# A change to a kernel

A Trainium2 kernel in Tile for eight cores. Each change is traced through the code before it is run; then its result is given, and at the end why.

## The inputs

From the reference program:

~~~python
D_MODEL = 2048
BATCH = 1
SEQ = 256
DEPTH = 1
MEM_LEN = 256
CHUNK = 64
EPS = 1e-6
GLA_HEADS = 4
GLA_DK = D_MODEL // 16
GLA_DV = D_MODEL // 8
GLA_QK = GLA_HEADS * GLA_DK
GLA_V = GLA_HEADS * GLA_DV
GLA_RANK = 16
GLA_TAU = 16.0
GDN_HEADS = 8
GDN_DK = D_MODEL // 16
GDN_DV = D_MODEL // 16
GDN_QK = GDN_HEADS * GDN_DK
GDN_V = GDN_HEADS * GDN_DV
CONV_W = 4
XA_HEADS = 4
XA_DH = D_MODEL // 8
XA_W = XA_HEADS * XA_DH
N_BRANCH = 3
D_FF = ((8 * D_MODEL // 3 + 255) // 256) * 256
IN_SIZES = (GLA_QK, GLA_QK, GLA_V, GLA_RANK, GLA_V,
            2 * GDN_QK + GDN_V, GDN_HEADS, GDN_HEADS, GDN_V,
            XA_W, N_BRANCH * D_MODEL)
W_IN_COLS = sum(IN_SIZES)
kernel_name = "hybrid_gla_gdn_memxattn_macaron"
~~~

## The kernel

This version passes the check below. Parts that the changes do not touch are left out, as marked.

~~~python
import ml_dtypes
import numpy as np
import concourse.bass as bass
from concourse import mybir
BF = mybir.dt.bfloat16
F32 = mybir.dt.float32
OP = mybir.AluOpType
AF = mybir.ActivationFunctionType
AX = mybir.AxisListType
GROUPS = [list(range(8))]
D = 2048
EPS = 1e-6
# ... lines 13 to 28 left out
def _constants():
    i = np.arange(128)
    j, f = i[:, None], i[None, :]
    eye = (j == f)
# ... lines 33 to 36 left out
    mats = [
        eye,
# ... lines 39 to 46 left out
        (j % 16) == (np.arange(240)[None, :] - 112),
    ]
    return np.concatenate([np.asarray(m, np.float32) for m in mats], axis=1).astype(ml_dtypes.bfloat16)
def kernel(tc, ins, outs):
# ... lines 51 to 63 stand in the diff
        def __getattr__(self, op):
            f = getattr(self.eng, op)
            def call(*a, **k):
                o = k["out"] if "out" in k else a[0]
                return issue(self.name, self.fixed + self.rate * size(o), lambda: f(*a, **k))
            return call
    PE = nc.tensor
    DVE = Engine("DVE", nc.vector, 0.07, 0.0009)
    ACT = Engine("ACT", nc.scalar, 0.12, 0.00085)
    def tt(o, a, b, op, eng=None):
        return (eng or DVE).tensor_tensor(out=o, in0=a, in1=b, op=op)
    def ts(o, a, s1, s2, op0, op1=None, eng=None):
        if op1 is None:
            return (eng or DVE).tensor_scalar(out=o, in0=a, scalar1=s1, scalar2=None, op0=op0)
        return (eng or DVE).tensor_scalar(out=o, in0=a, scalar1=s1, scalar2=s2, op0=op0, op1=op1)
    def stt(o, a, s, b, op0, op1):
        return DVE.scalar_tensor_tensor(out=o, in0=a, scalar=s, in1=b, op0=op0, op1=op1)
    tab = {"load": None, "acts": []}
    def order(after, before):
        tc.add_manual_dep(
            after.ins, before.ins.name,
# ... lines 85 to 91 left out
    def act(o, a, f, **kw):
        def go():
            r = nc.scalar.activation(out=o, in_=a, func=f, **kw)
            if f in (AF.Exp, AF.Ln, AF.Silu):
                order(r, tab["load"])
                tab["acts"].append(r)
            return r
        return issue("ACT", (0.22 if "accum_out" in kw else 0.12) + 0.00085 * size(o), go)
    def mm(o, l, r, start=True, stop=True):
        return issue("PE", max(0.21 if r.dtype == F32 else 0.03, size(r) * 0.000514 * (4 if r.dtype == F32 else 1)),
                     lambda: PE.matmul(o, lhsT=l, rhs=r, start=start, stop=stop))
    def transpose(o, a, e):
        return issue("PE", max(0.03, size(o) * 0.000514), lambda: PE.transpose(o, a, e))
# ... lines 105 to 120 left out
    pools = [
        tc.sbuf_pool(name="sb", bufs=1),
        tc.psum_pool(name="ps", bufs=1),
    ]
    sb = pools[0].__enter__()
    psp = pools[1].__enter__()
    def T(name, shape, dt=BF, tag=None, **kw):
        return sb.tile(shape, dt, name=name, tag=tag or name, **kw)
    turn = {}
    def bank(shape, dt, which):
# ... lines 131 to 133 left out
        return psp.tile(shape, dt, name="ps", tag="b%d" % b)
    def acc(shape, dt=F32, which="01"):
        return bank(shape, dt, which)
    def small(shape, dt=F32, which="67"):
        return bank(shape, dt, which)
    order_pe = tc.manual_schedule(engines={mybir.EngineType.PE, mybir.EngineType.Activation, mybir.EngineType.DVE})
# ... lines 140 to 146 stand in the diff
    loads, landed = [], {"n": 0, "t": 1.5}
    def arrive(name):
        while name not in done:
            what, cost, slot = loads[landed["n"]]
            landed["n"] += 1
            landed["t"] = max([landed["t"]] + [done[m] for m in slot if m in done]) + cost
            done[what] = landed["t"] + 0.5
        return done[name]
    def wdma(o, i, cost=None, name=None, slot=()):
        d = SP.dma_start(out=o, in_=i)
        n = int(np.prod(o.shape)) * 2 * (1 if cost is None else cost)
        if pace["on"]:
            left = pace["on"] - n
            for e, m in reversed(wd):
                if left < m:
                    tc.add_manual_dep(
                        d.ins, e.ins.name,
# ... lines 164 to 167 left out
        wd.append((d, n))
        if name is not None:
            loads.append((name, n / 0.31e6, slot))
        return d
# ... lines 172 to 179 stand in the diff
        for t in range(2):
            wdma(xt[t][:, c * 512:(c + 1) * 512], ins["x"][0, t * 128:(t + 1) * 128, c * 512:(c + 1) * 512])
    NC_ = 9 * 128 + 240
    cst = T("cst", [128, NC_])
    cdram = nc.inline_tensor(_constants(), name="cmats")
    nc.scalar.dma_start(out=cst[:, 0:128], in_=cdram[:, 0:128])
    vrow = T("vrow", [32, 128])
# ... lines 187 to 211 stand in the diff
            if before is not None:
                before(kt)
            wdma(wgu[kt // 4][:, kt % 4], w[0, kt * 128:(kt + 1) * 128, :].rearrange("p (g c) -> p g c", g=2)[:, :, bass.ds(ps_ * FC, FC)],
                 None, "%s%d" % (name, kt), (("pd1", "pd1", "pr1", "pr1")[kt // 4],))
        return wgu
    wgu = load_gu(ins["w_ffn1_gu"], "wgu", load_x)
    def load_dn(w, name):
        t = [T("%s%d" % (name, n), [128, 2, D], tag="N%d" % n) for n in (0, 2, 1)]
        for k in (0, 1, 2, 3, 4, 5):
            r = 64 if k == 5 else 128
            wdma(t[k // 2][0:r, k % 2, :], w[0, k * 128:k * 128 + r, :], None, name + str(k), ("gu%d" % (0, 2, 1)[k // 2],))
        return lambda k: t[k // 2][:, k % 2, :]
    wdn = load_dn(ins["w_ffn1_down"], "wdn")
    pace["on"] = WINDOW
    loads.clear()
    memt = [None, None]
    eye, upper, ones = (cst[:, 128 * n:128 * n + 128] for n in range(3))
# ... lines 229 to 234 left out
    transpose(pt[:, 0:32], vrow[:], eye[0:32, 0:32])
# ... lines 236 to 238 left out
    xw = T("xw", [128, 16, 256], tag="A8")
    def transposed(g, dst, src, gains, which="67"):
        p = small([128, 4, 256], BF, which)
        for d in range(4):
# ... lines 243 to 254 stand in the diff
        for t in range(2):
# ... lines 256 to 262 stand in the diff
                else:
                    DVE.tensor_tensor_reduce(out=j, in0=x, in1=x, scale=1.0, scalar=0.0, op0=OP.mult, op1=OP.add,
                                             accum_out=part[:, t, c:c + 1])
        yield
    parts = {}
    def row_stats(name, row, which):
        col = T(name + "c", [128, 2], F32)
        DVE.tensor_reduce(out=col[:], in_=parts[name][:], axis=AX.X, op=OP.add)
        rsqrt(col[:], col[:], scale=1.0 / D)
        cb = [T("cb%d" % t, [128, 128], F32) for t in range(2)]
        for t in range(2):
            ts(cb[t][:], onesf, col[:, t:t + 1], None, OP.mult)
        yield 1
        p = small([128, 256], F32, which)
        for t in range(2):
            mm(p[:, t * 128:(t + 1) * 128], cb[t][:], eyef)
# ... lines 279 to 289 stand in the diff
            self.acc = [bank([128, 2, n], F32, "%d" % m) for m in range(5)] + [None]
            self.rhs, self.t0, self.n, self.tail, self.wtail = rhs, t0, n, tail, None
        def step(self, m, kt):
            for g in range(2 if m < 5 else 1):
                w = wg(kt, m, g) if m < 5 else self.wtail(kt)
                mm(self.acc[m][:, g, :], w, self.rhs(kt), start=kt == 0 and g == 0,
# ... lines 296 to 300 left out
        def last(self, kts, rB=None):
            for m in (0, 1, 5, 2, 3, 4):
                if m == 5:
                    self.acc[5] = bank([128, 1, self.n], F32, self.tail)
# ... lines 305 to 309 left out
        def gate(self, m, c, rB):
            n = c.stop - c.start
            o = slice(self.t0 + c.start, self.t0 + c.stop)
            g = T("gs", [128, 256], F32, bufs=2)[:, 0:n]
            u = T("us", [128, 256], BF, tag="sq", bufs=2)[:, 0:n] if rB is not None and m < 5 else None
            r = 128 if m < 5 else 64
            pg = self.acc[m][:, 0, c]
            if rB is not None:
                tt(g, pg, rB[:, o], OP.mult)
                act(g[0:r], g[0:r], AF.Silu)
                if m < 5:
                    tt(u, self.acc[m][:, 1, c], rB[:, o], OP.mult)
            else:
                sigmoid(g[0:r], pg[0:r], [r, n], tmp=g[0:r])
                tt(g[0:r], g[0:r], pg[0:r], OP.mult)
            if m == 5:
                up = g[64:128] if rB is not None else pg[64:128]
                tt(actT[0][0:64, m, o], g[0:64], up, OP.mult)
            else:
                tt(actT[0][:, m, o], g, u if rB is not None else self.acc[m][:, 1, c], OP.mult)
    def down(h, wk, banks):
        ps = [bank([128, 512], F32, b) for b in banks]
        for k in (0, 1, 5, 2, 3, 4):
            r = 64 if k == 5 else 128
            for b in range(4):
                mm(ps[b][:], actT[0][0:r, k, h * 128:(h + 1) * 128], wk(k)[0:r, b * 512:(b + 1) * 512],
                   start=k == 0, stop=k == 4)
                if k == 4:
                    copy_out(h, b, ps[b])
            yield
        mark("dn%dc" % h)
        swap(h)
    def down_blocks(h, wk, banks):
        for b in range(4):
            p = bank([128, 512], F32, banks)
            for k in (0, 1, 2, 3, 4, 5):
                r = 64 if k == 5 else 128
                mm(p[:], actT[0][0:r, k, h * 128:(h + 1) * 128], wk(k)[0:r, b * 512:(b + 1) * 512], start=k == 0, stop=k == 5)
# ... lines 348 to 351 left out
    free_at = {"PE": 0.0, "DVE": 1.3, "ACT": 1.3, "X": 0.0}
    def hop(a, b):
        if a == b:
            return {"PE": 0.0, "ACT": 0.15}.get(a, 0.06)
        return 0.27 if b == "PE" else 0.2 if a == "PE" else 0.14
    class Task:
        def __init__(self, name, gen, need=(), loose=False):
            self.bonus = 0.4 if name in ("p0", "p1", "q0", "q1", "f0", "f1") else 0.2 if name in ("m0", "m1", "a0", "d0") else 0.0
            self.name, self.gen, self.need, self.loose = name, gen, need, loose
            self.buf, self.last, self.eng, self.pe, self.over = [], 0.0, "PE", 0.0, False
        def fetch(self):
            while not self.buf and not self.over:
# ... lines 364 to 367 left out
                self.last = max([self.last] + [done[n] for n in self.need])
                self.need = ()
                rec["buf"] = self.buf
                try:
                    w = next(self.gen)
                    if isinstance(w, tuple):
                        self.buf.append(("need", 0.0, w))
                    elif w:
                        self.buf.append(("join", 0.0, None))
                except StopIteration:
                    self.over = True
                    self.buf.append(("end", 0.0, None))
                rec["buf"] = None
            while self.buf and self.buf[0][0] in ("join", "need", "at"):
                k, _, w = self.buf.pop(0)
                if k == "need":
                    self.need = w
                elif k == "at":
                    self.pe = max(self.pe, arrive(w))
                    if not self.loose:
                        self.last = max(self.last, arrive(w))
                elif self.loose:
                    self.pe = max(self.pe, self.last + 0.27)
                if not self.buf:
                    return self.fetch()
# ... lines 393 to 399 stand in the diff
            if self.loose and e == "PE":
                t = self.pe
            return t if e == "X" else max(t, free_at[e])
# ... lines 403 to 408 stand in the diff
            if e == "mark":
                done[fn] = self.last
                return True
            fn()
            self.last, self.eng = t + cost, e
            if e == "PE":
                self.pe = self.last
            if e != "X":
                free_at[e] = self.last
            return True
    class Fill:
        bonus = 0.0
        def __init__(self, name, *parts):
            self.name, self.gen, self.main, self.over = name, seq(*parts), [], False
            self.pe, self.ends, self.npe, self.accs, self.gate = 0.0, [0.0], 0, [0], None
            self.side = Side(self)
        def fetch(self):
            pass
        def pull(self):
            w, sd = self.gate, self.side
# ... lines 429 to 432 left out
            elif isinstance(w, str):
                back = 1 if w == "acc" else 3
                self.main.append(("bar", 0, self.accs[-back] if len(self.accs) >= back else 0))
                self.accs.append(sd.total)
            elif w:
                self.main.append(("bar", 0, sd.total))
            rec["buf"] = raw = []
# ... lines 440 to 443 left out
            rec["buf"] = None
            for e in raw:
                if e[0] in ("PE", "at"):
                    self.main.append(e)
                    self.npe += e[0] == "PE"
                else:
                    sd.buf.append(e + (self.npe,))
                    sd.total += 1
            return True
        def start(self):
            while True:
# ... lines 455 to 459 left out
                if e == "PE":
                    return max(self.pe, free_at["PE"])
                if e == "at":
                    self.pe = max(self.pe, arrive(w))
                elif self.side.count < w:
                    return 1e9
                else:
                    self.pe = max(self.pe, self.side.times[w] + 0.27)
                self.main.pop(0)
        def emit(self):
            t = self.start()
            _, cost, fn = self.main.pop(0)
            fn()
            self.pe = free_at["PE"] = t + cost
            self.ends.append(self.pe)
# ... lines 475 to 477 left out
    class Side:
        bonus = 0.0
        def __init__(self, fill):
            self.name, self.fill, self.buf, self.count, self.total, self.last, self.eng = fill.name, fill, [], 0, 0, 0.0, None
            self.times, self.landed = [0.0], 0.0
        def fetch(self):
            pass
        def start(self):
# ... lines 486 to 491 stand in the diff
            if e == "X":
                return t
            return max(self.last + hop(self.eng, e), self.fill.ends[n] + 0.2, free_at[e])
        def emit(self):
            t = self.start()
            e, cost, fn, _ = self.buf.pop(0)
            self.count += 1
            if e == "mark":
                done[fn] = t
            else:
                fn()
# ... lines 503 to 510 stand in the diff
            return self.fill.finished() and not self.buf
    def schedule(tasks):
        while tasks:
            for t in tasks:
                t.fetch()
            tasks = [t for t in tasks if isinstance(t, Task) or not t.finished()]
# ... lines 517 to 521 left out
            t = tasks[next(n for n, w in enumerate(when) if w <= first + 0.01)]
            if not t.emit():
                tasks.remove(t)
    def mark(name):
        if rec["buf"] is not None:
            rec["buf"].append(("mark", 0.0, name))
    def after(name):
        if rec["buf"] is not None:
            rec["buf"].append(("at", 0.0, name))
    def seq(*parts):
        for name, gen, need in parts:
            if need:
                yield tuple(need)
            yield from gen
            mark(name)
# ... lines 537 to 544 left out
    def exchange(dst, src, mode, pat, h, cost=3.3):
        def go():
            with tc.collective(replica_groups=GROUPS, shared_outs=[dst], sems=1, stream="s%d" % h) as cc:
                (r,) = cc.sems
                inc = cc.remote_dma_broadcast_einops(dst, src, remote_sem=r, **{mode: pat})
                cc.wait_inc(r, inc, acquire=[dst])
# ... lines 551 to 560 stand in the diff
    uu = [[T("u%d_%d" % (s, h), [128, 8, 256], tag="u%d" % h) for h in range(2)] for s in range(2)]
    def u_k(u, kt):
        return u[:].rearrange("p r (b g t) -> p r b g t", b=2, g=8)[:, :, kt % 2, kt // 2, :]
    def sumsq(st, col, src, between=None):
        sq = T("sq", [128, 256], BF, bufs=2)
        ss = T("ss", [128, 1], F32, bufs=4)
# ... lines 567 to 570 left out
        r = T("rr", [128, 1], F32, bufs=4)
        rsqrt(r[:], st[:, col:col + 1])
        return r
    def post(h, wpost, res, hnew, p, st, late=None):
# ... lines 575 to 580 left out
        yw = T("yw", [128, 256], F32, bufs=2)
        r = sumsq(st, 0, y, lambda: tt(yw[:], y, wpost, OP.mult))
        stt(hnew, yw[:], r[:], res, OP.mult, OP.add)
        yield
    def prenorm(h, hcur, wpre, dst, st, which):
        hw = T("yw", [128, 256], F32, bufs=2)
        r = sumsq(st, 1, hcur, lambda: tt(hw[:], hcur, wpre, OP.mult))
        ub = T("sq", [128, 256], BF, bufs=2)
# ... lines 589 to 591 left out
        for b in range(2):
            transpose(pt[:, b * 128:(b + 1) * 128], ub[:, b * 128:(b + 1) * 128], eye)
        DVE.tensor_copy(usnd[h][:], pt[:])
        exchange(dst[:], usnd[h][:], "repeat", "R p f -> S p R f", h)
    def post_pre(h, wpost, res, hnew, wpre, dst, which, stat):
        p = bank([128, 258], F32, which)
        st = bank([128, 2], F32, stat) if stat else p[:, 256:258]
        yield from post(h, wpost, res, hnew[:], p, st)
        yield 1.6
        yield from prenorm(h, hnew[:], wpre, dst, st, which)
    h1 = [T("h1_%d" % h, [128, 256], F32) for h in range(2)]
    h2 = [T("h2_%d" % h, [128, 256], F32) for h in range(2)]
    gu = Gu(lambda kt: xw[:, kt, :], 0, 256, "5")
    for kt in range(9):
        if kt in (0, 1, 3, 5):
            transposed((kt + 1) // 2, xw, xt, pre1)
        gu.outer((kt,))
    f32c = T("f32c", [128, 4, 128], F32)
    DVE.tensor_copy(f32c[:, 0, :], eye)
# ... lines 611 to 625 stand in the diff
    p2 = small([128, 128], BF)
    transpose(p2[:, 0:16], v2[:], eye[0:16, 0:16])
    v2c = T("v2c", [128, 16], F32)
    DVE.tensor_copy(v2c[:], p2[:, 0:16])
    blr, glan, gdnn = v2c[:, 12:13], v2c[:, 13:14], v2c[:, 14:15]
    ts(v2c[:, 13:15], v2c[:, 13:15], SQ, None, OP.mult)
    dg = T("dg", [128, 12, 128])
    for n in range(12):
# ... lines 634 to 640 stand in the diff
    step(dn, 6)
    wmem = T("wmem", [128, 16, 256], tag="M")
    memt = [T("memt%d" % t, [128, D], tag="xt%d" % t) for t in range(2)]
    for t in range(2):
        wdma(memt[t][:], ins["mem"][0, t * 128:(t + 1) * 128, :])
    for k in range(0, 16, 8):
        wdma(wmem[:, k:k + 8, :], ins["w_mem_kv"][0].rearrange("(k p) c -> p k c", p=128)[:, k:k + 8, :])
# ... lines 648 to 675 stand in the diff
        DVE.tensor_copy(mvT[:].rearrange("p b m -> p (b m)"), kvall[:, bass.ds(pv // 2 + 4, 1), :].rearrange("p a f -> p (a f)"))
        p = small([128, 2, 256], BF, "3")
        for b in range(2):
            for m in range(2):
                transpose(p[:, m, b * 128:(b + 1) * 128], mvT[:, b, m * 128:(m + 1) * 128], eye)
        DVE.tensor_copy(mv[:], p[:])
        yield
    win = ins["w_in"][0].rearrange("(k p) c -> p k c", p=128)
    def wcols(t, j, off, n, name):
        for k in range(0, 16, 4):
            wdma(t[:, j, k:k + 4, :], win[:, k:k + 4, bass.ds(off, n)], 256 // n, name if k == 0 else name + str(k))
        return t[:, j]
    hs = ps_ // 2
# ... lines 689 to 692 left out
    w_dk = wcols(pr[0], 0, ps_ * 128 + 4112, 128, "dk")
    w_dq = wcols(pr[0], 1, ps_ * 128 + 3088, 128, "dq")
    w_dv = wcols(pr[1], 0, ps_ * 128 + 5136, 128, "dv")
    w_lk = wcols(pr[1], 1, hs * 128 + 512, 128, "lk")
    w_lq = wcols(pr[2], 0, hs * 128, 128, "lq")
    w_lv = wcols(T("w_lv", [128, 1, 16, 256], tag="g3"), 0, hs * 256 + 1024, 256, "lv")
    w_xq = wcols(T("w_xq", [128, 1, 16, 256]), 0, hs * 256 + 7200, 256, "xq")
    w_z = wcols(pr[2], 1, ps_ * 128 + 6176, 128, "z")
    w_r = wcols(T("w_r", [128, 1, 16, 128]), 0, ps_ * 128 + 2064, 128, "r")
    wgate = [wcols(T("wgate%d" % b, [128, 1, 16, 256], tag="N%d" % b), 0, ps_ * 256 + 8224 + 2048 * b, 256, "gate%d" % b)
             for b in (0, 2, 1)]
    ea = T("ea", [128, 1], F32)
    act(ea[:], gsc[:, 0:1], AF.Exp)
    xr = T("xr", [128, 3, 3 + 256])
    DVE.memset(xr[:, :, 0:3], 0.0)
# ... lines 708 to 711 left out
    def W(name, shape, dt=F32, bufs=1, tag=None):
        return WW(0, name, shape, dt, bufs, tag)
    scr = [T("scr%d" % n, [128, w], BF, tag=t) for n, (t, w) in enumerate((("snd1", 2048), ("rcv1", 2048), ("A8", 4096)))]
    free = [[t, 0, w] for t, w in zip(scr, (2048, 2048, 2560))]
# ... lines 716 to 725 left out
    def carve(shape, dt):
        n = int(np.prod(shape[1:]))
        words = n * (2 if dt is F32 else 1)
        f = next(f for f in free if f[1] + words <= f[2])
# ... lines 730 to 736 left out
    def WW(h, name, shape, dt=F32, bufs=1, tag=None):
        if h == 0:
            return T(name, shape, dt, bufs=bufs, tag=tag)
# ... lines 740 to 745 left out
        if len(ring[1]) < bufs:
            ring[1].append(carve(shape, dt))
        ring[0] += 1
        return ring[1][(ring[0] - 1) % bufs]
    def bh(ap, n):
        return ap.unsqueeze(1).broadcast_to([128, n, ap.shape[1]])
# ... lines 752 to 761 left out
    class Half:
# ... lines 763 to 766 left out
        def feat(self, name, w, o, c0=0, n=128):
            for kt in range(16):
                if kt % 4 == 0:
                    after(name + (str(kt) if kt and name != "sm" else ""))
# ... lines 771 to 777 stand in the diff
        smf = W("smf", [32, 128], F32)
# ... lines 779 to 802 stand in the diff
        yield from s.feat("lq", w_lq, p[:, 0, :])
        s.lqk = W("lqk", [128, 2, 128], BF, bufs=2)
        ACT.copy(s.lqk[:], p[:])
        yield "acc"
        p = acc([128, 2, 128])
        for b in range(2):
            yield from s.feat("lv", w_lv, p[:, b, :], 128 * b)
# ... lines 810 to 827 stand in the diff
                if kt % 4 == 0:
                    after("xq" + (str(kt) if kt else ""))
                mm(p[:, b, :], w_xq[:, kt, b * 128:(b + 1) * 128],
                   u_k(us, kt), start=kt == 0, stop=kt == 15)
                if kt % 4 == 3:
# ... lines 833 to 838 stand in the diff
        yield from s.feat("z", w_z, p[:, 0, :])
        yield from s.feat("r", w_r, p[:, 1, :])
        e = W("zre", [128, 2, 128], BF)
        sigmoid(e[:], p[:], [128, 2, 128], tmp=sgf())
        s.zz = W("zz", [128, 2, 128], BF, bufs=2)
        stt(s.zz[:, 0, :], p[:, 0, :], gdnn, e[:, 0, :], OP.mult, OP.mult)
        stt(s.zz[:, 1, :], p[:, 1, :], glan, e[:, 1, :], OP.mult, OP.mult)
    def gates(h, s):
        s.sg = {}
        for n, b in enumerate((0, 2, 1)):
            yield "acc"
            p = acc([128, 2, 128])
# ... lines 851 to 857 left out
            g = W("sg%d" % b, [128, 2, 128], BF, bufs=2)
            sigmoid(g[:], p[:], [128, 2, 128], tmp=sgf())
            s.sg[b] = g
            if h == 1:
                mark("gu%d" % b)
    def sgf():
        return T("sgf", [128, 2, 128], F32, bufs=2, tag="gs")[:]
    def dec(h, s):
        W = lambda *a, **k: WW(h, *a, **k)
        sm = lambda shape, dt=F32: bank(shape, dt, ("45", "67")[h])
        yield 0.7
        ba = W("ba", [128, 2])
        DVE.tensor_copy(ba[:].unsqueeze(2), s.smt[:, 16:32].rearrange("p (b a) -> p b a", b=2)[:, :, bass.ds(pv, 1)])
        s.bet = bet = W("bet", [128, 1])
        l = W("gl1", [128, 1])
        act(l[:], ba[:, 1:2], AF.Abs, bias=dtc[:])
        act(l[:], l[:], AF.Exp, scale=-1.0)
        act(l[:], l[:], AF.Ln, bias=1.0)
        mx = W("gmx", [128, 1])
        ts(mx[:], ba[:, 1:2], dtc[:], 0.0, OP.add, OP.max)
        gn = W("gn", [128, 1])
        stt(gn[:], l[:], mx[:], ea[:], OP.add, OP.mult)
        gb = W("gb", [128, 2, 128])
        ts(gb[:, 0, :], onesf, gn[:], None, OP.mult)
        sigmoid(bet[:], ba[:, 0:1], [128, 1], W)
        ts(gb[:, 1, :], onesf, bet[:], None, OP.mult)
        yield 2.6
        pg = sm([128, 3, 128])
        mm(pg[:, 0, :], gb[:, 0, :], upperf)
        mm(pg[:, 2, 0:1], upperf, gn[:])
        mm(pg[:, 1, :], gb[:, 1, :], eyef)
        s.G = G = W("Gcol", [128, 2])
        DVE.tensor_copy(G[:, 0:1], pg[:, 2, 0:1])
        ts(G[:, 1:2], pg[:, 0, 127:128], -1.0, None, OP.mult)
        Xf = W("Xf", [128, 384], tag="sgt")[:, 0:256].rearrange("p (a b) -> p a b", a=2)
        s.X = X = W("X", [128, 2, 128], BF)
        ts(Xf[:, 0, :], pg[:, 0, :], G[:, 0:1], 0.0, OP.subtract, OP.max)
        ts(Xf[:, 1, :], pg[:, 0, :], G[:, 0:1], 0.0, OP.subtract, OP.min)
        act(X[:, 0, :], Xf[:, 0, :], AF.Exp, scale=-1.0)
        act(X[:, 1, :], Xf[:, 1, :], AF.Exp)
        tt(X[:, 0, :], X[:, 0, :], upper, OP.mult)
        tt(X[:, 1, :], X[:, 1, :], nb16l, OP.mult)
        s.Xb = Xb = W("Xb", [128, 128], BF)
        tt(Xb[:], X[:, 0, :], pg[:, 1, :], OP.mult)
        if h == 1:
            s.eg = eg = W("eg", [128, 128], BF)
            act(eg[:], pg[:, 0, :], AF.Exp, scale=-1.0)
    def gdn(h, s):
        W = lambda *a, **k: WW(h, *a, **k)
# ... lines 907 to 910 left out
        for n in (1, 0, 2):
            for w in range(4):
                x = xr[:, n, h * 128 + w:h * 128 + w + 128]
# ... lines 914 to 921 left out
        tt(sil[:], cps[:], e[:], OP.mult)
# ... lines 923 to 927 left out
        rs = W("crs", [128, 2, 128], BF)
        rsqrt(rs[:], p[:], tmp=W("rtmp", [128, 384], tag="sgt")[:, 0:256].rearrange("p (a b) -> p a b", a=2))
        qk = W("qk", [128, 2, 128], BF)
        tt(qk[:], sil[:, 0:2, :], rs[:], OP.mult)
        qT, kT = qk[:, 0, :], qk[:, 1, :]
        yield 1.3
        pk = sm([128, 2, 128])
        mm(pk[:], kT, qk[:])
# ... lines 936 to 938 left out
        tt(ar[:], pk[:, 1, :], Xb[:], OP.mult)
        L = W("L", [128, 5, 128], BF)
        stt(L[:, 0, :], pk[:, 1, :], bet[:], X[:, 1, :], OP.mult, OP.mult)
        tt(L[:, 1:5, :], bh(ar[:], 4), mstack, OP.mult)
        TT = W("TT0", [128, 2, 128], BF, bufs=4, tag="TT")
        tt(TT[:], L[:, 0:2, :], bh(eye, 2), OP.add)
        at = W("at", [128, 128], BF)
        tt(at[:], pk[:, 0, :], X[:, 0, :], OP.mult)
        def update(TT, P, n):
# ... lines 948 to 951 left out
            T2 = W("TT%d" % n, [128, 2, 128], BF, bufs=4, tag="TT")
            tt(T2[:], TT[:], pu[:], OP.add)
            return T2
        if h == 0:
            yield 0.7
            pkt = sm([128, 128], BF)
            transpose(pkt[:], kT, eye)
            ACT.copy(kt_[:], pkt[:])
        cur = L[:, 0:2, :]
        for n in range(3):
# ... lines 962 to 967 left out
            P = W("P%d" % n, [128, 2, 128], BF, bufs=2, tag="PP")
            ACT.copy(P[:, 0:w, :], pp[:, 0:w, :])
            TT = yield from update(TT, P, n + 1)
            cur = P
        for n in range(3):
            yield 0.7
            px = sm([128, 128])
            mm(px[:], L[:, 2 + n, :], TT[:, 0, :])
            Xm = W("Xm%d" % n, [128, 128], BF, bufs=2, tag="Xm")
            ACT.copy(Xm[:], px[:])
# ... lines 978 to 986 left out
        R = W("R", [128, 128], BF)
# ... lines 988 to 1031 left out
    def gla(h, s):
# ... lines 1033 to 1044 left out
        DVE.tensor_tensor_scan(out=P[:], data0=onesf, data1=l[:], initial=0.0, op0=OP.mult, op1=OP.add)
# ... lines 1046 to 1064 left out
        at = W("lat", [128, 128], BF)
# ... lines 1066 to 1071 left out
        else:
# ... lines 1073 to 1077 left out
            pk = sm([128, 128], BF)
# ... lines 1079 to 1104 left out
    def xa(h, s):
# ... lines 1106 to 1111 left out
        DVE.tensor_reduce(out=mx[:, 0:1], in_=pS[:], axis=AX.X, op=OP.max)
# ... lines 1113 to 1116 left out
        DVE.reciprocal(out=ri[:], in_=mx[:, 1:2])
# ... lines 1118 to 1130 left out
        ACT.copy(opay[h][:, 256:384].rearrange("p (b t) -> p b t", b=2), po[:])
    wup = {}
    for b, (k, tag) in ((0, ("w_up_gla", "wup0")), (2, ("w_up_xa", "wup2")), (1, ("w_up_gdn", "wup1"))):
        t = T("wup%d" % b, [128, 8, 256], tag=tag)
        for k0 in (0, 4):
            wdma(t[:, k0:k0 + 4, :], ins[k][0].rearrange("(k p) c -> p k c", p=128)[:, k0:k0 + 4, :], None, "up%d%d" % (b, k0))
        wup[b] = t
    wout = T("wout", [128, 2, D], tag="M")
    for k in range(2):
        for c in (0, 1024):
            wdma(wout[:, k, c:c + 1024], ins["w_out"][0, k * 128:(k + 1) * 128, c:c + 1024], None, "out%d%d" % (k, c))
    wgu = load_gu(ins["w_ffn2_gu"], "wgv")
    wdn2 = load_dn(ins["w_ffn2_down"], "wdo")
    hv = [Half(0), Half(1)]
    snd2 = [T("sndb%d" % h, [128, D], tag="snd%d" % h) for h in range(2)]
    rcv2 = [T("rcvb%d" % h, [128, D], tag="rcv%d" % h) for h in range(2)]
    def gather(h):
        exchange(oall[h][:], opay[h][:], "repeat", "R p f -> S p R f", h, 4.2)
        yield
    def mix(h, s):
        mixT = T("mixT", [128, 2, 128])
        m = []
        for b in (0, 2, 1):
            yield "acc"
            p = acc([128, 2, 128], F32, "67" if h else "45")
# ... lines 1156 to 1164 left out
            tt(t[:], p[:], s.sg[b][:], OP.mult)
            m.append(t)
            if b == 2:
                tt(m[0][:], m[0][:], t[:], OP.add)
        tt(mixT[:], m[0][:], m[2][:], OP.add)
# ... lines 1170 to 1172 left out
        for b in range(4):
            yield "acc4" if h else "acc"
# ... lines 1175 to 1178 left out
        mark("mc%d" % h)
# ... lines 1180 to 1182 left out
    class Gu2:
        def __init__(self, h):
            self.h, self.u = h, uu[1][h]
            self.acc = [bank([128, 4, 128], F32, b) for b in "014"]
        def step(self, m, kt, lastkt):
            p = self.acc[m // 2]
# ... lines 1189 to 1192 left out
        def gate(self, j):
            p, h = self.acc[j], self.h
            o = slice(h * 128, h * 128 + 128)
            n = 2 if j < 2 else 1
            g = T("gs", [128, 2, 128], F32, bufs=2)
# ... lines 1198 to 1200 left out
            else:
                sigmoid(g[:], pv_[:, 0], None, tmp=g[:])
                tt(g[:], g[:], pv_[:, 0], OP.mult)
            if n == 2:
                tt(actT[0][:, 2 * j:2 * j + 2, o], g[:], pv_[:, 1], OP.mult)
            else:
                tt(actT[0][:, 4, o], g[:, 0, :], p[:, 1, :], OP.mult)
                tt(actT[0][0:64, 5, o], g[0:64, 1, :], p[64:128, 2, :], OP.mult)
    def ffn2(h):
        g = Gu2(h)
        for kt in range(12):
# ... lines 1212 to 1216 left out
        if h == 0:
            actT[0] = T("actT2", [128, 6, 256], tag="actT")
# ... lines 1219 to 1222 left out
        for j in range(3):
# ... lines 1224 to 1227 left out
            else:
                for kt in range(12, 16):
                    g.step(4, kt, 15)
                yield ("pk",)
# ... lines 1232 to 1234 left out
            mark("ga%d%d" % (j, h))
# ... lines 1236 to 1239 left out
        ps = [bank([128, 512], F32, b) for b in "2367"]
        for bs in ((0, 1), (2, 3)) if h == 1 else ((0, 1, 2, 3),):
            for j in range(3):
                yield from wait_gate(h, j)
                for k in (2 * j, 2 * j + 1):
                    after("wdo%d" % k)
                    r = 64 if k == 5 else 128
                    for b in bs:
                        mm(ps[b][:], actT[0][0:r, k, h * 128:(h + 1) * 128], wdn2(k)[0:r, b * 512:(b + 1) * 512],
                           start=k == 0, stop=k == 5)
                        if k == 5:
                            copy_out(h, b, ps[b])
                    yield
            if h == 1:
                c = slice(bs[0] * 512, bs[0] * 512 + 1024)
                exchange(rcv[h][:, c], snd[h][:, c], "rearrange", "R (S a) f -> S (R a) f", bs[0] // 2 + 1)
                if bs[0] == 0:
                    mark("F1a")
        if h == 0:
            swap(h)
    def pack():
        wtl = T("wtl2", [128, 16, 2, 64], tag="w_r")
        late["tail"] = lambda kt: wtl[:, kt].rearrange("p g c -> p (g c)")
        for g in range(4):
            after("wgv%d" % (4 * g + 3))
            DVE.tensor_copy(wtl[:, 4 * g:4 * g + 4], wgu[g][:, :, :, 640:704])
# ... lines 1266 to 1268 left out
    def finish(h):
        ho = T("ho", [128, 256], BF, tag="usnd%d" % h)
        yield from post(h, post2, h2[h][:], ho[:], bank([128, 256], F32, "5"), bank([128, 2], F32, "20"[h]), "F1" if h else None)
        def store():
            SP.dma_start(out=out[0, h * 128:(h + 1) * 128, :], in_=fin[h][:].rearrange("p r f -> p (r f)"))
# ... lines 1274 to 1284 stand in the diff
    dn1 = Fill("dn1", ("dn1", down(1, wdn, "1234"), ()))
    kvf = Fill("kv", ("kv", mem_kv(), ()))
    m0 = Fill("m0", ("m0", mix(0, hv[0]), ("o0", "ga0")))
    m1 = Fill("m1", ("m1", mix(1, hv[1]), ("o1", "ga1", "m0")))
    m0.bonus = m0.side.bonus = m1.bonus = 0.2
    schedule([
        Task("f0", finish(0), ("F0", "q1")),
        Task("f1", finish(1), ("F1a", "f0")),
        Task("p0", post_pre(0, post1, xo[:, 0, :], h1[0], premix, uu[0][0], "6", "0"), ("dn0",)),
# ... lines 1294 to 1301 stand in the diff
        fill.side, fill2.side,
        Task("o0", gather(0), ("d0", "l0", "x0")),
        Task("o1", gather(1), ("d1", "l1", "x1")),
        Task("pk", pack(), ("q0", "pr1")),
        Task("mr", mem_ready(), ("kv", "p1")),
        Task("a1", dec(1, hv[1]), ("ps1", "kvc")),
# ... lines 1308 to 1316 stand in the diff
        p.__exit__(None, None, None)
~~~

## The check

Each version is built for the chip and then run in the instruction-level simulator with its race detector on. The run must end, and the outputs must be finite and agree with the reference within bounds. A version can fail by a data race, a semaphore race, a deadlock, NaN or inf, wrong values, a read of memory that it has not written, or a refusal by the build. The simulator fills memory that was never written with NaN and refuses most reads of bytes that still belong to an earlier tile. Tile gives a tile its slot at its first write; tiles of one tag take their slots in the order in which the code first writes them, while other ready work may be reordered; a deadlock over slots is found when the kernel is built.

## Change 1, to the kernel above

~~~diff
--- before.py
+++ after.py
@@ -51,13 +51,13 @@
     nc = tc.nc
     out = outs[0]
     POOL, SP = nc.gpsimd, nc.sync
-    rec = {"buf": None}
+    rec = {"buf": None, "free": False}
     def size(ap):
         return int(np.prod(ap.shape[1:]))
     def issue(eng, cost, fn):
         if rec["buf"] is None:
             return fn()
-        rec["buf"].append((eng, cost, fn))
+        rec["buf"].append((eng + "*" if rec["free"] and eng != "PE" else eng, cost, fn))
     class Engine:
         def __init__(self, name, eng, fixed, rate):
             self.name, self.eng, self.fixed, self.rate = name, eng, fixed, rate
@@ -140,7 +140,6 @@
     order_pe.__enter__()
     epsc = T("epsc", [128, 1], F32)
     DVE.memset(epsc[:], EPS)
-    cp = POOL.partition_id()
     ps_ = SP.partition_id()
     pv = nc.vector.partition_id()
     wd, pace = [], {"on": None}
@@ -172,8 +171,10 @@
     table("natural_log_exp_and_others")
     xt = [T("xt%d" % t, [128, D]) for t in range(2)]
     def load_x(kt):
-        if kt == 3:
+        if kt == 7:
             wdma(cst[:, 128:], cdram[:, 128:])
+        if kt == 12:
+            small_loads()
         if kt not in (0, 1, 3, 5):
             return
         c = (kt + 1) // 2
@@ -187,25 +188,26 @@
     for n, k in enumerate(("n_ffn1_pre", "mem_norm")):
         nc.scalar.dma_start(out=vrow[n * 16:(n + 1) * 16, :], in_=ins[k][0, :].rearrange("(r c) -> r c", c=128))
     gbc = T("gbc", [128, 5, 256])
-    for n, k in enumerate(("n_ffn1_post", "n_mix_pre", "n_mix_post", "n_ffn2_pre", "n_ffn2_post")):
-        POOL.dma_start(out=gbc[:, n, :], in_=ins[k][0, :].rearrange("(g o i) -> g o i", g=8, o=1).broadcast_to([8, 16, 256]))
     post1, premix, postmix, pre2, post2 = (gbc[:, n, :] for n in range(5))
-    hg, eh = cp // 2, cp % 2
     xo = T("xo", [128, 2, 256])
-    for h in range(2):
-        POOL.dma_start(out=xo[:, h, :], in_=ins["x"][0, bass.ds(cp * 16 + h * 128, 16), :].rearrange("a (g i) -> g a i", g=8))
     v2 = T("v2", [16, 128])
     DVE.memset(v2[:], 0.0)
-    for s in range(3):
-        POOL.dma_start(out=v2[4 * s:4 * s + 4, :], in_=ins["gdn_conv"][0, :, bass.ds(cp * 128 + s * 1024, 128)])
-    POOL.dma_start(out=v2[12:13, :], in_=ins["gla_b_lr"][0:1, bass.ds(hg * 128, 128)])
-    POOL.dma_start(out=v2[13:14, :], in_=ins["gla_norm"][0:1, bass.ds(eh * 128, 128)])
-    POOL.dma_start(out=v2[14:15, :], in_=ins["gdn_norm"][0:1, :])
     wlr2 = T("wlr2", [16, 128])
-    POOL.dma_start(out=wlr2[:], in_=ins["gla_w_lr2"][0, :, bass.ds(hg * 128, 128)])
     gsc = T("gsc", [128, 2])
-    POOL.dma_start(out=gsc[:, 0:1], in_=ins["gdn_a_log"][0, bass.ds(cp, 1)].partition_broadcast(128))
-    POOL.dma_start(out=gsc[:, 1:2], in_=ins["gdn_dt_bias"][0, bass.ds(cp, 1)].partition_broadcast(128))
+    hg, eh = ps_ // 2, ps_ % 2
+    def small_loads():
+        for s in range(3):
+            SP.dma_start(out=v2[4 * s:4 * s + 4, :], in_=ins["gdn_conv"][0, :, bass.ds(ps_ * 128 + s * 1024, 128)])
+        SP.dma_start(out=v2[12:13, :], in_=ins["gla_b_lr"][0:1, bass.ds(hg * 128, 128)])
+        SP.dma_start(out=v2[13:14, :], in_=ins["gla_norm"][0:1, bass.ds(eh * 128, 128)])
+        SP.dma_start(out=v2[14:15, :], in_=ins["gdn_norm"][0:1, :])
+        SP.dma_start(out=gsc[:, 0:1], in_=ins["gdn_a_log"][0, bass.ds(ps_, 1)].partition_broadcast(128))
+        SP.dma_start(out=gsc[:, 1:2], in_=ins["gdn_dt_bias"][0, bass.ds(ps_, 1)].partition_broadcast(128))
+        for n, k in enumerate(("n_ffn1_post", "n_mix_pre", "n_mix_post", "n_ffn2_pre", "n_ffn2_post")):
+            SP.dma_start(out=gbc[:, n, :], in_=ins[k][0, :].rearrange("(g o i) -> g o i", g=8, o=1).broadcast_to([8, 16, 256]))
+        for h in range(2):
+            SP.dma_start(out=xo[:, h, :], in_=ins["x"][0, bass.ds(ps_ * 16 + h * 128, 16), :].rearrange("a (g i) -> g a i", g=8))
+        SP.dma_start(out=wlr2[:], in_=ins["gla_w_lr2"][0, :, bass.ds(hg * 128, 128)])
     def load_gu(w, name, before=None):
         wgu = [T("%s%d" % (name, g), [128, 4, 2, FC], tag="g%d" % g) for g in range(4)]
         for kt in range(16):
@@ -243,12 +245,14 @@
             k = 4 * g + d
             for t in range(2):
                 transpose(p[:, d, t * 128:(t + 1) * 128], src[t][:, k * 128:(k + 1) * 128], eye)
+        rec["free"] = True
         for d in range(4):
             k = 4 * g + d
             if d % 2 == 0:
                 ts(dst[:, k, :], p[:, d, :], gains[:, k:k + 1], None, OP.mult)
             else:
                 act(dst[:, k, :], p[:, d, :], AF.Copy, scale=gains[:, k:k + 1])
+        rec["free"] = False
     def squares(src, name, junk, eng):
         part = parts.setdefault(name, None) or T(name + "p", [128, 2, 4], F32)
         parts[name] = part
@@ -256,7 +260,7 @@
             for c in range(4):
                 if (c % 2 == 1) != (eng == "ACT"):
                     continue
-                j = junk[:, c % 2 * 512:c % 2 * 512 + 512]
+                j = junk[c % 2]
                 x = src[t][:, c * 512:(c + 1) * 512]
                 if eng == "ACT":
                     act(j, x, AF.Square, accum_out=part[:, t, c:c + 1])
@@ -279,11 +283,9 @@
         DVE.tensor_copy(row[:], p[:])
     def wg(kt, m, g):
         return wgu[kt // 4][:, kt % 4, g, m * 128:(m + 1) * 128]
-    def pack_tail(name):
-        wtl = T(name, [128, 16, 2, 64], tag="w_r")
-        for g in range(4):
+    def pack_tail(wtl, gs):
+        for g in gs:
             DVE.tensor_copy(wtl[:, 4 * g:4 * g + 4], wgu[g][:, :, :, 640:704])
-        return lambda kt: wtl[:, kt].rearrange("p g c -> p (g c)")
     actT = [T("actT", [128, 6, 256])]
     class Gu:
         def __init__(self, rhs, t0, n, tail):
@@ -393,7 +395,7 @@
         def start(self):
             if not self.buf:
                 return 1e9
-            e = self.buf[0][0]
+            e = self.buf[0][0].rstrip("*")
             if e in ("end", "mark"):
                 return self.last
             t = self.last + hop(self.eng, e)
@@ -403,6 +405,7 @@
         def emit(self):
             t = self.start()
             e, cost, fn = self.buf.pop(0)
+            e = e.rstrip("*")
             if e == "end":
                 done[self.name] = self.last
                 return False
@@ -486,6 +489,8 @@
             if not self.buf or len(self.fill.ends) <= self.buf[0][3]:
                 return 1e9
             e, _, _, n = self.buf[0]
+            if e[-1] == "*":
+                return max(self.fill.ends[n] + 0.2, free_at[e[:-1]])
             t = max(self.last, self.fill.ends[n])
             if e == "mark":
                 return max(t, self.landed)
@@ -503,8 +508,9 @@
                 if e == "X":
                     self.landed = t + cost
                 else:
-                    self.last, self.eng = t + cost, e
-                    free_at[e] = self.last
+                    e = e.rstrip("*")
+                    self.last, self.eng = max(self.last, t + cost), e
+                    free_at[e] = t + cost
             self.times.append(self.last)
             return True
         def finished(self):
@@ -551,10 +557,12 @@
         issue("X", cost, go)
     def copy_out(h, b, p):
         o = snd[h][:, b * 512:(b + 1) * 512]
+        rec["free"] = True
         if b % 2 == 0:
             DVE.tensor_copy(o, p[:])
         else:
             ACT.copy(o, p[:])
+        rec["free"] = False
     def swap(h):
         exchange(rcv[h][:], snd[h][:], "rearrange", "R (S a) f -> S (R a) f", h)
     usnd = [T("usnd%d" % h, [128, 256]) for h in range(2)]
@@ -611,15 +619,19 @@
     DVE.tensor_copy(f32c[:, 1:3, :].rearrange("p a b -> p (a b)"), cst[:, 128:384])
     DVE.tensor_copy(f32c[:, 3, :], cst[:, 1024:1152])
     eyef, upperf, onesf, meanf = (f32c[:, n, :] for n in range(4))
-    junkx = T("junk", [128, 1024], BF, tag="wup0")
+    jx = T("junk", [128, 2, 512], BF, tag="wup0")
+    junkx = [jx[:, 0, :], jx[:, 1, :]]
     for e in ("ACT", "DVE"):
         for _ in squares(xt, "rx", junkx, e):
             pass
     rB = T("rxr", [128, 256], F32, tag="rowst")
     rst = row_stats("rx", rB, "67")
     next(rst)
+    wtl = T("wtl", [128, 16, 2, 64], tag="w_r")
+    pack_tail(wtl, (0, 1))
     gu.outer(range(9, 12))
     run(rst)
+    pack_tail(wtl, (2, 3))
     table("silu_and_others")
     for g in (post1, post2):
         ts(g, g, 0.5, None, OP.mult)
@@ -634,7 +646,7 @@
         ts(dg[:, n, :], eye, v2c[:, n:n + 1], None, OP.mult)
     dtc = T("dtc", [128, 1], F32)
     DVE.tensor_copy(dtc[:], gsc[:, 1:2])
-    gu.wtail = pack_tail("wtl")
+    gu.wtail = lambda kt: wtl[:, kt].rearrange("p g c -> p (g c)")
     run(gu.last(range(12, 16), rB))
     table("natural_log_exp_and_others")
     dn = down(0, wdn, "5670")
@@ -648,28 +660,29 @@
     memw = T("memw", [128, 16, 256], tag="A8")
     run(dn)
     kv = T("kv", [128, 2, 256])
-    junkm = memw[:, 8:16, :].rearrange("p a b -> p (a b)")
+    rM = T("rmr", [128, 256], F32, tag="rowst")
     def mem_kv():
-        rM = T("rmr", [128, 256], F32, tag="rowst")
         for g in range(4):
             yield "acc"
             transposed(g, memw, memt, gmem, "57")
-        yield ("sqA", "sqD")
-        yield from row_stats("rm", rM, "7")
-        mark("kvt")
-        yield ("pd0",)
+        ps = []
         for b in range(2):
-            p = acc([128, 256], F32, "76")
+            yield "acc"
+            p = acc([128, 256], F32, "57")
             for kt in range(16):
                 mm(p[:], wmem[:, kt, b * 128:(b + 1) * 128], memw[:, kt, :], start=kt == 0, stop=kt == 15)
                 if kt % 4 == 3:
                     yield
-            tt(kv[:, b, :], p[:], rM[:], OP.mult)
+            ps.append(p)
+        yield ("rs",)
+        for b in range(2):
+            tt(kv[:, b, :], ps[b][:], rM[:], OP.mult)
         mark("kvc")
-        exchange(kvall[:], kv[:].rearrange("p b m -> p (b m)"), "repeat", "R p f -> S p R f", 2, 7.0)
+        exchange(kvall[:], kv[:].rearrange("p b m -> p (b m)"), "repeat", "R p f -> S p R f", 2, 6.0)
     kvall = T("kvall", [128, 8, 512], tag="A8")
     mkT = T("mkT", [128, 2, 256])
     mvT = T("mvT", [128, 2, 256])
+    junkm = [t[:].rearrange("p b m -> p (b m)") for t in (mkT, mvT)]
     mv = T("mv", [128, 2, 256])
     def mem_ready():
         DVE.tensor_copy(mkT[:].rearrange("p b m -> p (b m)"), kvall[:, bass.ds(pv // 2, 1), :].rearrange("p a f -> p (a f)"))
@@ -771,7 +784,7 @@
                 mm(o, w[:, kt, c0:c0 + n], self.ut(kt), start=kt == 0, stop=kt == 15)
                 if kt % 4 == 3:
                     yield
-    def proj_sm(h, s):
+    def proj_gdn(h, s):
         yield "acc"
         p = acc([32, 128])
         yield from s.feat("sm", wsm, p[:], 0, 32)
@@ -779,24 +792,22 @@
         ACT.copy(smf[:], p[:])
         s.lrT = W("lrT", [16, 128], BF, bufs=2)
         DVE.tensor_copy(s.lrT[:], p[0:16, :])
-        yield "acc"
-        p = acc([128, 128])
-        yield from s.feat("dk", w_dk, p[:])
-        pk = p
-        yield "acc"
-        yield 1
-        p = acc([128, 32])
-        transpose(p[:], smf[:], eyef[0:32, 0:32])
-        ACT.copy(xr[:, 1, 3 + h * 128:3 + (h + 1) * 128], pk[:])
-        s.smt = W("smt", [128, 32], F32, bufs=2)
-        DVE.tensor_copy(s.smt[:], p[:])
-    def proj_gdn(h, s):
-        for n, nm, w in ((0, "dq", w_dq), (2, "dv", w_dv)):
+        for n, nm, w in ((1, "dk", w_dk), (0, "dq", w_dq), (2, "dv", w_dv)):
             yield "acc"
             p = acc([128, 128])
             yield from s.feat(nm, w, p[:])
             ACT.copy(xr[:, n, 3 + h * 128:3 + (h + 1) * 128], p[:])
+            if n == 0:
+                yield "acc"
+                p = acc([128, 32])
+                transpose(p[:], smf[:], eyef[0:32, 0:32])
+                s.smt = W("smt", [128, 32], F32, bufs=2)
+                DVE.tensor_copy(s.smt[:], p[:])
+                mark("ps%d" % h)
     def proj_gla(h, s):
+        us = T("usel", [128, 4, 256], BF, tag="actT")
+        DVE.tensor_copy(us[:].rearrange("p r f -> p (r f)"),
+                        s.u[:, bass.ds((pv % 2) * 4, 4), :].rearrange("p r f -> p (r f)"))
         yield "acc"
         p = acc([128, 2, 128])
         yield from s.feat("lk", w_lk, p[:, 1, :])
@@ -810,18 +821,6 @@
         lvT = W("lvT", [128, 2, 128], BF)
         ACT.copy(lvT[:], p[:])
         yield "acc"
-        yield 1
-        p = acc([128, 256], BF)
-        for b in range(2):
-            transpose(p[:, b * 128:(b + 1) * 128], lvT[:, b, :], eye)
-        s.lv = W("lv", [128, 256], BF, bufs=2)
-        ACT.copy(s.lv[:], p[:])
-    def proj_xa(h, s):
-        us = T("usel", [128, 4, 256], BF, tag="actT")
-        DVE.tensor_copy(us[:].rearrange("p r f -> p (r f)"),
-                        s.u[:, bass.ds((pv % 2) * 4, 4), :].rearrange("p r f -> p (r f)"))
-        yield "acc"
-        yield 1
         p = acc([128, 2, 64])
         for b in range(2):
             for kt in range(16):
@@ -833,6 +832,13 @@
                     yield
         s.xq = W("xq", [128, 2, 64], BF, bufs=2)
         ACT.copy(s.xq[:], p[:])
+        mark("px%d" % h)
+        yield "acc"
+        p = acc([128, 256], BF)
+        for b in range(2):
+            transpose(p[:, b * 128:(b + 1) * 128], lvT[:, b, :], eye)
+        s.lv = W("lv", [128, 256], BF, bufs=2)
+        ACT.copy(s.lv[:], p[:])
     def proj_z(h, s):
         yield "acc"
         p = acc([128, 2, 128])
@@ -1274,11 +1280,10 @@
         exchange(fin[h][:], ho[:].rearrange_multi_partition("(g a) i -> g a i", g=8), "repeat", "R g a i -> S (R a) g i", h)
         issue("X", 0.0, store)
     done["dn0"] = 3.4
-    fill = Fill("fill", ("ps0", proj_sm(0, hv[0]), ("p0", "dn1c")), ("pd0", proj_gdn(0, hv[0]), ()),
-                ("ps1", proj_sm(1, hv[1]), ("p1",)), ("pd1", proj_gdn(1, hv[1]), ()),
-                ("pl0", proj_gla(0, hv[0]), ()), ("px0", proj_xa(0, hv[0]), ()), ("pz0", proj_z(0, hv[0]), ()),
+    fill = Fill("fill", ("pd0", proj_gdn(0, hv[0]), ("p0", "dn1c")), ("pd1", proj_gdn(1, hv[1]), ("p1",)),
+                ("pl0", proj_gla(0, hv[0]), ()), ("pz0", proj_z(0, hv[0]), ()),
                 ("ga0", gates(0, hv[0]), ()),
-                ("pl1", proj_gla(1, hv[1]), ()), ("px1", proj_xa(1, hv[1]), ()), ("pz1", proj_z(1, hv[1]), ()),
+                ("pl1", proj_gla(1, hv[1]), ()), ("pz1", proj_z(1, hv[1]), ()),
                 ("pr1", iter(()), ()),
                 ("ga1", gates(1, hv[1]), ()))
     fill2 = Fill("fill2", ("F0", ffn2(0), ("q0", "ga1")), ("F1", ffn2(1), ("q1",)))
@@ -1294,8 +1299,12 @@
         Task("p1", post_pre(1, post1, xo[:, 1, :], h1[1], premix, uu[0][1], "2", "3"), ("dn1",)),
         Task("q0", post_pre(0, postmix, h1[0][:], h2[0], pre2, uu[1][0], "4", "5"), ("m0",)),
         Task("q1", post_pre(1, postmix, h1[1][:], h2[1], pre2, uu[1][1], "5", None), ("m1", "q0")),
+        kvf.side, kvf,
+        Task("sqA", squares(memt, "rm", junkm, "ACT"), ()),
+        Task("sqD", squares(memt, "rm", junkm, "DVE"), ()),
+        Task("rs", row_stats("rm", rM, "6"), ("sqA", "sqD", "p0")),
         dn1.side, dn1, m0.side, m0, m1.side, m1,
-        Task("a0", dec(0, hv[0]), ("ps0", "kvt")),
+        Task("a0", dec(0, hv[0]), ("ps0", "kvc")),
         Task("d0", gdn(0, hv[0]), ("pd0", "a0")),
         Task("l0", gla(0, hv[0]), ("pl0", "mr")),
         Task("x0", xa(0, hv[0]), ("px0", "mr")),
@@ -1308,9 +1317,7 @@
         Task("d1", gdn(1, hv[1]), ("pd1", "a1", "mr")),
         Task("l1", gla(1, hv[1]), ("pl1", "l0")),
         Task("x1", xa(1, hv[1]), ("px1", "x0")),
-        Task("sqA", squares(memt, "rm", junkm, "ACT"), ()),
-        Task("sqD", squares(memt, "rm", junkm, "DVE"), ()),
-        kvf.side, kvf, fill2, fill,
+        fill2, fill,
     ])
     order_pe.__exit__(None, None, None)
     for p in reversed(pools):
~~~

### Trace

**1. Hunks in order.**
- `rec` gains "free"; `issue` tags non-PE entries "DVE*" or "ACT*".
- `cp = POOL.partition_id()` goes.
- `load_x` loads `cst[:, 128:]` at kt 7 and calls `small_loads()` at kt 12. The Pool loads of gbc, xo, v2, wlr2 and gsc move to SP, using `ps_`.
- `transposed` and `copy_out` set "free" around their copies.
- `squares` takes a junk list (`jx`, later mkT/mvT).
- `pack_tail` is split and runs earlier (wtl, tag w_r).
- Task and Side handle "*".
- `mem_kv`: banks 5/7, no inner row_stats, both products held until "rs"; rM is hoisted (tag rowst).
- `proj_sm` merges into `proj_gdn`, `proj_xa` into `proj_gla` (usel, tag actT); marks ps and px move.
- Task list: kvf, sqA and sqD move forward, rs is new on bank 6, a0 needs kvc.

**2. Moved loads.** `small_loads` is called inside `load_gu(ins["w_ffn1_gu"], "wgu", load_x)`, after its `def`, after v2, wlr2, gsc, gbc and xo exist, and after `hg, eh = ps_ // 2, ps_ % 2`. Is v2 zeroed first? `DVE.memset(v2[:], 0.0)` is traced before the row DMAs, so those are ordered after it. The first gbc reader shown is `ts(g, g, 0.5, ...)`, later. f32c reads `cst[:, 128:384]` after `load_gu` has been traced. The later load_gu call, "wgv", passes no `before`, so nothing is loaded twice. Each destination keeps its shape.

The Trainium skill's DMA page ties casts to GpSimd; are the moved loads casts? Input dtypes are not printed, but x, the weights and n_ffn1_pre already reach bf16 tiles through SP or ACT queues. A leftover use of `cp` would be in omitted lines; none is printed.

**3. The "*" tag.** Can it reach a test that does not know it? Task `start` and `emit` both use `rstrip("*")`. In `Fill.pull`, only "PE" and "at" go to main; "DVE*" goes to the side. `Side.start` uses `free_at[e[:-1]]` after the test `len(self.fill.ends) <= self.buf[0][3]`, so a copy is never emitted before its matmuls. Side entries still pop in order; only the modelled time loses `self.last`. `self.last = max(...)` keeps the "dn1c" mark and the swap behind all four copies. No "X" is issued while free is True. Lines 517 to 521 are left out; they build `when`.

**4. squares and junk.** ACT takes odd c and writes junk[1]; DVE takes even c and writes junk[0]. `jx[:, n, :]` and mkT/mvT flattened are each [128, 512], as is x. mkT is later overwritten by `mem_ready`, a Task needing "kv", and kv waits for rs, which needs sqA and sqD. So the real copies into mkT and mvT follow the junk writes.

**5. pack_tail.** `pack_tail(wtl, (0, 1))` reads wgu[0] and wgu[1], kt 0..7; `(2, 3)` reads kt 8..15. All 16 groups of wtl are written before `gu.last` reads them. Can DVE wait for ever on kt 15's load? That DMA goes to a first-use slot and pacing is still None; the DVE memset it follows on SP (through the v2 rows) is earlier in DVE order. Closed.

**6. Fill bars in the projections.** An "acc" bar is `self.accs[-1]`, the side total at the previous acc, while `yield 1` waited for everything. Several `yield 1` are gone.
- smf: written after group sm; the acc before dk records a total including it; the acc before dq waits for that total; the transpose comes one acc later.
- usel: copied before proj_gla's first acc, which records it; the second acc (before lv) waits for it; the xq matmuls come after the third.
- lvT: recorded at the acc before xq, waited for at the acc before the transposes.

All three producers are therefore emitted before their PE readers. Banks 0/1 alternate, and the one-group-back bar covers the copies two groups back.

usel(1) reuses usel(0)'s slot. Its copy carries an npe counting all pl0 matmuls, so those are emitted first. actT's last readers, dn1, precede because pd0 needs dn1c.

**7. mem_kv bars.** Trips: g0 pulls bar 0 and leaves total 4; g1 bar 0, total 8; g2 bar 4, total 12; g3 bar 8, total 16. The next "acc" (b = 0) pulls bar 12, not 16. So are memw[:, 12..15], written by side entries 13..16, emitted before the matmuls kt = 12..15? No bar says so; the old `yield 1` in row_stats did.

What remains is the modelled time. The g3 copies become startable at ends[32] + 0.2. Each costs 0.07 + 256·0.0009 = 0.30 on DVE or 0.12 + 0.22 = 0.34 on ACT, two per engine. Matmul kt 0 starts no earlier than `times[12] + 0.27`, and kt 12 comes after 12 · 256 · 0.000514 = 1.58.

Starting from `free_at` 1.3, the g2 copies end near 3.7. The g3 copies can then start 0.2 after the g3 transposes, while kt 12 starts at least 1.58 after them. A square on ACT (0.22 + 0.44 = 0.66) can delay one turn, but kvf.side stands before sqA and sqD in the list, so it takes the next turn. dn1 competing for PE only delays the matmuls. p0, with its larger bonus, starts at 3.4 with matmuls and then short dependent operations, so it leaves gaps. About 1 µs of margin remains, so the copies are emitted first. This is not structural, and it depends on the omitted selection lines. If it failed, the matmul would read unwritten memw.

**8. Banks 5/7 held until rs.** g0..g3 and then b0, b1 alternate on key "57". b0 takes g2's bank (bar 12 covers its copies) and b1 takes g3's bank (bar 16). Both sums then wait for `tt(kv...)`, which waits for rs. Could PE meet another write to bank 5 or 7 in between? a0, d0 (45) and a1 (67) need kvc directly or indirectly; l0 and x0 need mr and thus kv; p0 uses 6/0, dn1 1 to 4, p1 2/3, fill 0/1. rs uses bank 6 after p0 has finished with it. No circular wait.

**9. rM, kvall and names.** rM shares rowst with rB, whose readers in `gu.last` precede. kvall shares A8 with memw; its exchange is emitted after all 32 kv matmuls, so memw can be released. scr on A8 is carved in part by h = 1 work: dec(1) takes about 1.8k words and fits `scr[0]`, and d1 needs mr. "kvt" has no remaining user. "ps0"/"ps1" are marked after `s.smt` is written and "px0"/"px1" after `s.xq`. "pd1", "pr1" and "pl0" still exist.

**10. Order of fill.** pd1 precedes pl0 and needs p1, which needs only dn1; dn1 needs nothing from fill. smf has one slot, and pd1's write counts all pd0 matmuls, the transpose among them. No cycle.

**11. Weighing.** Nothing certain fails. The riskiest access is the b = 0, kt 12..15 read of memw, held only by modelled time: the free start `max(self.fill.ends[n] + 0.2, free_at[e[:-1]])` against twelve earlier matmuls. Next are the unseen dtypes of the small inputs moved to SP. The forecast is that the check passes; a failure would most likely be a read of unwritten memw.

Verdict before the run: it passes the check (chance of passing: 75 in 100).

### Result

The version passed the check.

## Why change 1 passed

A near version deadlocked:

~~~text
concourse.bass_interp.DeadlockException: Deadlock detected!
Tile kvall_581 (needed by I-915, InstRemoteDMABroadcastHostgenTriggerAnt from kernel.py::553) is waiting for a slot of tag 'A8' of pool 'sb' (bufs=1); all of that tag's slots are held by memw_572.
Tile ps_787 (needed by I-788, InstMatmult from kernel.py::102) is waiting for a slot of tag 'b5' of pool 'ps' (bufs=1); all of that tag's slots are held by ps_737.
Tile junkm_579 (needed by I-756, InstActivation from kernel.py::94) is waiting for a slot of tag 'w_xq' of pool 'sb' (bufs=1); all of that tag's slots are held by w_xq_616.
[cut]
~~~

From that version to this one:

~~~diff
--- before.py
+++ after.py
@@ -261,5 +261,5 @@
                 if (c % 2 == 1) != (eng == "ACT"):
                     continue
-                j = junk[:, c % 2 * 512:c % 2 * 512 + 512]
+                j = junk[c % 2]
                 x = src[t][:, c * 512:(c + 1) * 512]
                 if eng == "ACT":
@@ -620,5 +620,6 @@
     DVE.tensor_copy(f32c[:, 3, :], cst[:, 1024:1152])
     eyef, upperf, onesf, meanf = (f32c[:, n, :] for n in range(4))
-    junkx = T("junk", [128, 1024], BF, tag="wup0")
+    jx = T("junk", [128, 2, 512], BF, tag="wup0")
+    junkx = [jx[:, 0, :], jx[:, 1, :]]
     for e in ("ACT", "DVE"):
         for _ in squares(xt, "rx", junkx, e):
@@ -660,5 +661,4 @@
     run(dn)
     kv = T("kv", [128, 2, 256])
-    junkm = T("junkm", [128, 1024], BF, tag="w_xq")
     rM = T("rmr", [128, 256], F32, tag="rowst")
     def mem_kv():
@@ -683,4 +683,5 @@
     mkT = T("mkT", [128, 2, 256])
     mvT = T("mvT", [128, 2, 256])
+    junkm = [t[:].rearrange("p b m -> p (b m)") for t in (mkT, mvT)]
     mv = T("mv", [128, 2, 256])
     def mem_ready():
~~~

The change lists `kvf` before the tasks that run `squares(memt, "rm", junkm, ...)`, and the products of `mem_kv` no longer wait for them, so the scratch can no longer safely be the upper half of `memw`. The place most easily broken is where that scratch lives. `junkm = [t[:].rearrange("p b m -> p (b m)") for t in (mkT, mvT)]` puts it in tiles with default tags of their own. No earlier tile of those tags must be released, and `mem_ready` overwrites them only after "kv".

The near version had `junkm = T("junkm", [128, 1024], BF, tag="w_xq")`. The deciding rule is the check's: a slot is given at first write, in code order. `w_xq`'s loads are issued by `wcols` before `schedule` emits any square, so `w_xq_616` took the slot although `junkm_579` was created first. I-756, likely the ACT square, then waits for the last projection reading `w_xq`.

Those projections stand in `fill`, likely behind I-788 on PE, which waits for bank `b5`. `ps_737` holds it, likely a `mem_kv` transpose bank whose ACT copies stand behind I-756. `memw_572` stays held, so `kvall_581` waits too. The cycle is found while building; nothing reaches a chip.

The trace in hindsight. The forecast was right. The deciding place is step 4, but it only ordered the junk writes before `mem_ready`; it did not ask which tile of the tag is written first, the risk that the near version shows. Step 8 found the holding of banks 5 and 7 free of a cycle, which stands only because the squares need no slot that `fill` must free. Step 7's recount holds: bar 12 before the first product, copies of 0.30 and 0.34, 1.58 for twelve matmuls. Its margin is an estimate on partly left-out scheduler lines; the pass settles the emitted order here. Step 2's unseen dtypes of the moved loads are settled for the build and simulator only.

To carry over. When scratch moves to another tag and its writer is emitted by a later schedule, list that tag's tiles by first write, not by creation. Then check that the earlier holder's last reader does not wait, through an engine queue or a PSUM bank, on the scratch's writer.
